# A change to a kernel

A Trainium2 kernel in Tile for eight cores. Each change is traced through the code before it is run; then its result is given, and at the end why.

## The inputs

From the reference program:

~~~python
D_MODEL = 1024
BATCH = 1
SEQ = 1024
DEPTH = 1
GDN_HEADS = 4
GDN_DK = 128
GDN_DV = 128
CONV_WIDTH = 4
GLA_HEADS = 4
GLA_DK = 128
GLA_DV = 256
GLA_GATE_RANK = 16
GLA_TAU = 16.0
CHUNK = 64
D_FF = 4 * D_MODEL
EPS = 1e-6
GDN_QK = GDN_HEADS * GDN_DK
GDN_V = GDN_HEADS * GDN_DV
GLA_QK = GLA_HEADS * GLA_DK
GLA_V = GLA_HEADS * GLA_DV
IN_SPLITS = (GDN_QK, GDN_QK, GDN_V, GDN_V, GDN_HEADS, GDN_HEADS,
             GLA_QK, GLA_QK, GLA_V, GLA_V, GLA_GATE_RANK,
             D_MODEL, D_MODEL)
IN_COLS = sum(IN_SPLITS)
kernel_name = 'hybrid_gdn_gla_sqrelu_sandwich'
_drawn_inputs = setup_float32
def setup_float32(seed: int = 0) -> dict:
    key = jax.random.key(0)
    ks = jax.random.split(key, 20)
    f32 = jnp.float32
    L, D = DEPTH, D_MODEL
    def normal(k, shape, scale):
        return jax.random.normal(k, shape, f32) * scale
    def gain(k, shape):
        return 1.0 + 0.02 * jax.random.normal(k, shape, f32)
    x = jax.random.normal(ks[0], (BATCH, SEQ, D), f32)
    w_in = normal(ks[1], (L, D, IN_COLS), D ** -0.5)
    conv_w = normal(ks[2], (L, CONV_WIDTH, 2 * GDN_QK + GDN_V), CONV_WIDTH ** -0.5)
    a_log = jnp.log(jax.random.uniform(ks[3], (L, GDN_HEADS), f32, 1.0, 16.0))
    dt = jnp.exp(jax.random.uniform(ks[4], (L, GDN_HEADS), f32, np.log(1e-3), np.log(1e-1)))
    dt_bias = dt + jnp.log(-jnp.expm1(-dt))
    gdn_norm = gain(ks[5], (L, GDN_DV))
    gla_gate_w2 = normal(ks[6], (L, GLA_GATE_RANK, GLA_QK), GLA_GATE_RANK ** -0.5)
    gla_gate_b = normal(ks[7], (L, GLA_QK), 0.01)
    gla_norm = gain(ks[8], (L, GLA_DV))
    w_out_a = normal(ks[9], (L, GDN_V, D), GDN_V ** -0.5)
    w_out_b = normal(ks[10], (L, GLA_V, D), GLA_V ** -0.5)
    w_o = normal(ks[11], (L, D, D), D ** -0.5)
    norm_mix_pre = gain(ks[12], (L, D))
    norm_mix_post = gain(ks[13], (L, D))
    norm_mlp_pre = gain(ks[14], (L, D))
    norm_mlp_post = gain(ks[15], (L, D))
    w_mlp_up = normal(ks[16], (L, D, D_FF), D ** -0.5)
    w_mlp_down = normal(ks[17], (L, D_FF, D), D_FF ** -0.5)
    return {'x': x, 'w_in': w_in, 'conv_w': conv_w, 'a_log': a_log, 'dt_bias': dt_bias,
            'gdn_norm': gdn_norm, 'gla_gate_w2': gla_gate_w2, 'gla_gate_b': gla_gate_b,
            'gla_norm': gla_norm, 'w_out_a': w_out_a, 'w_out_b': w_out_b, 'w_o': w_o,
            'norm_mix_pre': norm_mix_pre, 'norm_mix_post': norm_mix_post,
            'norm_mlp_pre': norm_mlp_pre, 'norm_mlp_post': norm_mlp_post,
            'w_mlp_up': w_mlp_up, 'w_mlp_down': w_mlp_down}
def setup_float32(seed=0):
    import zlib
    import numpy as np
    out = dict(_drawn_inputs(seed))
    spreads = {}
    factors = {'gdn_norm': 17.31,
     'gla_gate_b': 8.0,
     'gla_norm': 20.397,
     'norm_mix_post': 3.685,
     'norm_mlp_pre': 13.608,
     'norm_mlp_post': 17.882}
    for name, (base, spread) in spreads.items():
        noise = np.random.default_rng([zlib.crc32(name.encode()), seed]).standard_normal(out[name].shape)
        drawn = base * np.exp(spread * noise) if base else spread * noise
        out[name] = __import__('jax').numpy.asarray(drawn.astype(out[name].dtype))
    for name, factor in factors.items():
        out[name] = (out[name] * factor).astype(out[name].dtype)
    return out
def setup_inputs():
    return {k: jnp.asarray(v).astype(jnp.bfloat16) for k, v in setup_float32(0).items()}
~~~

## The kernel

This version passes the check below. Parts that the changes do not touch are left out, as marked.

~~~python
import numpy as np
import ml_dtypes
from concourse import bass, mybir
from concourse.libnrt import PhysicalAddress, logical_to_physical_core_id
BF = mybir.dt.bfloat16
F32 = mybir.dt.float32
ALU = mybir.AluOpType
ACT = mybir.ActivationFunctionType
P = 128
NEG = -1.0e30
EPS = 1e-6
G4 = ("core_b", "hbm")
def input_shard_spec():
    return {
        "w_mlp_up": (None, None, G4),
        "w_mlp_down": (None, G4, None),
        "gla_gate_w2": (None, None, G4),
        "gla_gate_b": (None, G4),
        "a_log": (None, G4),
        "dt_bias": (None, G4),
    }
def bf16_constants():
    p = np.arange(P)[:, None]
    f = np.arange(P)[None, :]
    blocks = {}
    blocks["ident"] = (p == f) * 1.0
# ... lines 27 to 40 left out
def tail_constants():
    p = np.arange(P)[:, None]
    f = np.arange(P)[None, :]
    x = np.arange(132)[None, :] - 3
    sel = ((x % 4 == 0) & (x // 4 == p % 32)) * 1.0
    return (p // 4 == f // 4).astype(np.float32), sel.astype(ml_dtypes.bfloat16)
def row_constants():
    z, o = np.zeros(P), np.ones(P)
    both = np.stack([o, o])
    dec = np.stack([z, o])
    eye = np.eye(2)
    sgn = np.array([[1.0], [-1.0]])
    reset = (np.arange(512) % P != 0) * 1.0
    mask = np.stack([np.zeros(512), reset])
    return np.concatenate([both, dec, eye, sgn], axis=1).astype(np.float32), mask.astype(ml_dtypes.bfloat16)
def kernel(tc, ins, outs):
# ... lines 57 to 60 left out
    V, S, T, GP, SY = nc.vector, nc.scalar, nc.tensor, nc.gpsimd, nc.sync
# ... lines 62 to 70 left out
    NOSYNC = mybir.DependencyInfo(mybir.DependencyClass.NoSync, mybir.DependencyReason.DATA)
    with tc.sbuf_pool(name="sb", bufs=1) as pool, tc.psum_pool(name="ps", bufs=1) as pp:
        def sb(shape, dt, name, **k):
            return pool.tile(shape, dt, name=name, **k)
        def mm_ps(name, shape=(P, 512), dt=F32):
            return pp.tile(list(shape), dt, name=name, tag="mm", bufs=3)
        def gd_ps(name, shape=(P, 512), dt=F32):
            return pp.tile(list(shape), dt, name=name, tag="gd", bufs=5)
        table = {"load": None, "ops": []}
        def act_phase(set_name):
            p = S.preload_act_table_set(set_name)
            for o in table["ops"]:
                tc.add_manual_dep(p.ins, o, NOSYNC, reason="act table")
            table["load"], table["ops"] = p.ins, []
        def A(out, in_, func, **k):
            i = S.activation(out, in_, func, **k)
            tc.add_manual_dep(i.ins, table["load"].name, NOSYNC, reason="act table")
            table["ops"].append(i.ins.name)
            return i
        def rsqrt_act(out, in_, scale, eps_t, bias=0.0, tmp=None):
            A(tmp, in_, ACT.Ln, bias=eps_t, scale=scale)
            A(out, tmp, ACT.Exp, scale=-0.5, bias=bias)
        LNEXP, SILU = "natural_log_exp_and_others", "silu_and_others"
# ... lines 94 to 101 left out
        r_out = [sb([P, 8, 256], BF, f"r_out{t}") for t in range(4)]
# ... lines 103 to 105 left out
        with cctx as cc:
# ... lines 107 to 110 left out
            def arms():
                for arm in tc.SwitchCoreId([mybir.EngineType.Pool], n=128):
                    me = arm.logical % 8
                    base = arm.logical - me
                    def dst(ap, r, sem):
                        pa = PhysicalAddress.from_phys(
                            logical_to_physical_core_id(base + r, arm.node_id_4, trn_type="TRN2"))
                        return bass.Dst(ap, rid=pa.rid, pnc=pa.pnc, write_sem=sem.sem)
                    yield me, dst
            def scatter4(tile, whole, src, slot):
                sem = sem_of[id(tile)]
                for me, dst in arms():
                    g0, m = me // 4 * 4, me % 4
                    cc.remote_dma_fused([bass.RemoteDMATransfer(
                        dma_engine_mask=0xF << (4 * j), srcs=[src(m, j)],
                        dsts=[dst(slot(m), g0 + j, sem)], alu_op=bass.HOSTGEN_ALU_COPY) for j in range(4)], local_sem=sent)
                posted.append((16, whole))
                cc.wait_inc(sem, 16, acquire=[tile[:]])
            cb = sb([P, carr.shape[1]], BF, "cb")
            cr = sb([2, rarr.shape[1]], F32, "cr")
            def C(n, w=P):
                return cb[:, coff[n]:coff[n] + w]
# ... lines 133 to 197 left out
            def to_f32(src, shape, name):
                t = sb(shape, F32, name)
                GP.tensor_copy(t[:], src)
                return t
# ... lines 202 to 208 left out
            def keep_warm(n, name):
                pw = mm_ps(name)
                for i in range(n):
                    T.matmul(pw[:], zw[:, 0:P], zw[:], start=True, stop=True)
            with tc.manual_schedule(engines={eng.PE, eng.DVE, eng.Activation}):
# ... lines 214 to 218 left out
                def rs(t):
                    rsqrt_act(rsx[:, t:t + 1], ssx[:, t:t + 1], 1.0 / 1024, eps_t, tmp=tmpx[:, t:t + 1])
                def sqv(t):
                    V.scalar_tensor_tensor(ht[t][:], xt[t][:], 1.0, xt[t][:], op0=ALU.mult, op1=ALU.mult, accum_out=ssx[:, t:t + 1])
                def sqa(t):
                    S.activation(ht[t][:], xt[t][:], ACT.Square, accum_out=ssx[:, t:t + 1])
                tps = [gd_ps(f"tp{i}", (P, 2, 512), BF) for i in range(4)]
                def norm(t):
                    V.tensor_scalar(ht[t][:], xt[t][:], rsx[:, t:t + 1], None, op0=ALU.mult)
                    for k in range(8):
                        T.transpose(tps[k // 2][:, k % 2, t * P:(t + 1) * P], ht[t][:, k * P:(k + 1) * P], ident)
# ... lines 230 to 243 left out
                for k in range(8):
                    if k not in (3, 5, 7):
                        V.tensor_scalar(hT[:, k, :], tps[k // 2][:, k % 2, :], wpre_f[:, k:k + 1], None, op0=ALU.mult)
                    else:
                        S.activation(hT[:, k, :], tps[k // 2][:, k % 2, :], ACT.Copy, scale=wpre_f[:, k:k + 1])
# ... lines 249 to 256 left out
                def proj_mm(ps, w, lo, ks, width=P):
                    for k in ks:
                        T.matmul(ps[0:width, :], w[:, k, lo:lo + width], hT[:, k, :], start=(k == 0), stop=(k == 7))
# ... lines 260 to 267 left out
                V.tensor_scalar(rows[0][:], pjs[0:2, :], rc[:, 1:2], r_sgn, op0=ALU.add, op1=ALU.mult)
                V.tensor_scalar(rsx[0:3, 4:5], rsx[0:3, 4:5], flag[0:3, :], None, op0=ALU.mult)
                V.tensor_scalar(hh[:], xh[:], rsx[0:3, 4:5], None, op0=ALU.mult)
                ps1 = mm_ps("pj1")
                proj_mm(ps1, wa[1], 0, range(4))
# ... lines 273 to 286 left out
                def halo(s, ph):
                    for k in range(8):
                        T.matmul(ph[:, 0:3], wa[s][:, k, :], hTh[:, k, :], start=(k == 0), stop=(k == 7))
                    V.tensor_copy(raw[s][:, 0:3], ph[:, 0:3])
                def conv(s, pc, taps=range(4)):
                    for jj in taps:
                        T.matmul(pc[:], dg[:, s * 4 + jj, :], raw[s][:, jj:jj + 512], start=(jj == 0), stop=(jj == 3))
# ... lines 294 to 296 left out
                V.scalar_tensor_tensor(rows[2][:], rows[0][:], 0.0, rows[1][:], op0=ALU.min, op1=ALU.subtract)
                V.tensor_scalar(rows[2][:], rows[2][:], ea[:], None, op0=ALU.mult)
                R = rows[0]
                V.tensor_tensor_scan(R[:], r_mask[0:2, :], rows[2][:], 0.0, op0=ALU.mult, op1=ALU.add)
# ... lines 301 to 308 left out
                sg = sb([P, 512], BF, "sg")
                def sigmoid(i, pc, out=None):
                    if i == 0:
                        A(tf[:], pc[:], ACT.Exp, scale=-1.0)
                    elif i == 1:
                        A(tf[:], tf[:], ACT.Ln, bias=one_t)
                    else:
                        A(out[:], tf[:], ACT.Exp, scale=-1.0)
# ... lines 317 to 329 left out
                gcol = colv[:, 0:8].rearrange("p (c a) -> p c a", a=2)[:, :, 1]
                def dec_mm(pd, sel_, mask, part):
                    if part == 0:
                        T.matmul(pd[:].rearrange("p c t -> p (c t)"), sel_, R[:], start=True, stop=False)
                    else:
                        T.matmul(pd[:], ident, C(mask).unsqueeze(1).broadcast_to((P, 4, P)), start=False, stop=True)
                def dec_sub(i, pd):
                    d = sb([P, 4, P], F32, "dtmp", tag=["vk", "xh"][i])
                    V.tensor_tensor(d[:], pd[:], gcol.unsqueeze(2).broadcast_to((P, 4, P)), op=ALU.subtract)
                    return d
# ... lines 340 to 357 left out
                D = [sb([P, 4, P], BF, f"D{i}") for i in range(2)]
                A(D[0][:], dt0[:], ACT.Exp)
                kq = sb([P, 4, 2, P], BF, "kq")
                aq = sb([P, 4, 2, P], BF, "aq")
                ch4 = lambda t: t[:].rearrange("p (c t) -> p c t", c=4)
                V.tensor_tensor(kq[:, :, 0, :], ch4(qkv[1]), ch4(rn), op=ALU.mult)
                def attn_mm(i, pk):
                    for c in range(4):
                        T.matmul(pk[:, c, :], kq[:, c, 0, :], kq[:, c, i, :], start=True, stop=True)
# ... lines 367 to 375 left out
                for l in range(7):
                    (V if l < 2 else GP).tensor_tensor(cn[:, l, :, :], aq[:, :, 0, :], C(f"lev{l}").unsqueeze(1).broadcast_to((P, 4, P)), op=ALU.mult)
                    if l == 0:
                        XT = sb([P, 4, P], BF, "XT", bufs=2)
# ... lines 380 to 388 left out
                pdc = sb([P, 8], F32, "pdc")
                fl = lambda t: t[:].rearrange("p c t -> p (c t)")
                gk = sb([P, 8, 64], BF, "gk", tag="gk")
                gq = sb([P, 8, 64], BF, "gq")
# ... lines 393 to 403 left out
                H = {}
                def fillers():
# ... lines 406 to 432 left out
                    def pv_mm(pv, t2, t, ks):
                        for k in ks:
                            T.matmul(pv[:, t, :], hT[:, k, (2 * t2 + t) * P:(2 * t2 + t + 1) * P], wv[:, k, :], start=(k == 0), stop=(k == 7))
# ... lines 436 to 490 left out
                    yield
                    sprev = None
                    for c in range(8):
                        h0 = 64 * (c % 2)
# ... lines 495 to 546 left out
                def fill(n=1):
                    for _ in range(n):
                        next(gen, None)
                fill(2)
                pX = gd_ps("pX", (P, 4, P))
# ... lines 552 to 554 left out
                X = sb([P, 4, P], BF, "X", bufs=2)
                hs = [slice(0, 2), slice(2, 4)]
                def evac2(s, out, in_):
                    if s == 0:
                        V.tensor_copy(out, in_)
                    else:
                        S.activation(out, in_, ACT.Copy)
# ... lines 562 to 564 left out
                for l in range(1, 7):
                    M = sb([P, 4, P], BF, "M", bufs=2)
# ... lines 567 to 574 left out
                    fill(1)
                    Xn = sb([P, 4, P], BF, "X", bufs=2) if l < 6 else None
                    XTn = sb([P, 4, P], BF, "XT", bufs=2)
                    def upd(old, lhs, rhs, new, name):
                        pxs = []
                        for s in range(2):
                            px = gd_ps(name, (P, 2, P))
                            if s == 1:
                                T.matmul(px[:], ident, old[:, hs[s], :], start=True, stop=False)
                            for c in range(2):
                                T.matmul(px[:, c, :], lhs[:, 2 * s + c, :], rhs[:, 2 * s + c, :], start=(s == 0), stop=(s == 0 or c == 1))
                            pxs.append(px)
                        V.tensor_tensor(new[:, hs[0], :], pxs[0][:], old[:, hs[0], :], op=ALU.add)
                        S.activation(new[:, hs[1], :], pxs[1][:], ACT.Copy)
# ... lines 589 to 593 left out
                    X, XT = Xn, XTn
                vk = H["vk"]
                uw = sb([P, 4, 2, P], BF, "uw2")
                MT = sb([P, 4, P], BF, "MT", tag="D0")
# ... lines 598 to 615 left out
                Z = sb([P, 4, 2, P], BF, "Z", tag="dg")
                GP.memset(Z[:, 0, 0, :], 0.0)
                GP.tensor_copy(Z[:, 0, 1, :], ident)
                for c in range(4):
# ... lines 620 to 626 left out
                    else:
                        V.tensor_copy(st[:, 0:P], pz[:, 0, :])
                while "state" not in H:
                    fill(1)
                sem = sem_of[id(r_st)]
# ... lines 632 to 642 left out
                def zr_mm(i, ks):
                    w_, lo = ((wr, 0), (wr, P), (wa[3], 0))[i]
                    if i not in pzr:
                        pzr[i] = mm_ps(f"pjr{i}")
                    proj_mm(pzr[i], w_, lo, ks)
                def zr_out(i):
                    gi = (1, 2, 0)[i]
                    A(zr[i][:], pzr[i][:], ACT.Silu)
                    V.tensor_scalar(zr[i][:], zr[i][:], gnw_f[:, gi:gi + 1], None, op0=ALU.mult)
                qd = sb([P, 4, P], BF, "qd")
                GP.tensor_tensor(qd[:], kq[:, :, 1, :], H["egr"][:], op=ALU.mult)
# ... lines 654 to 668 left out
                V.copy_predicated(at[:], C("gmask").bitcast(mybir.dt.uint16).unsqueeze(1).broadcast_to((P, 4, P)), pat[:])
                pg = gd_ps("pg", (P, 3, P))
                for c in range(1, 4):
                    T.matmul(pg[:, c - 1, :], Z[:, c, 1, :], qe[:, c, :], start=True, stop=True)
                S.activation(qg[:, 1:4, :], pg[:], ACT.Copy)
                zr_mm(1, range(4, 8))
                zr_out(1)
                po = gd_ps("po")
                for c in range(4):
                    T.matmul(po[:, c * P:(c + 1) * P], uw[:, c, 0, :], aq[:, c, 1, :], start=(c == 0), stop=False)
                    if c > 0:
                        T.matmul(po[:, c * P:(c + 1) * P], Z[:, c, 0, :], qe[:, c, :], start=False, stop=False)
                pob = [gd_ps("pob0"), gd_ps("pob1")]
                for e in range(2):
                    for t in range(4):
                        o = pob[e][:, t * P:(t + 1) * P]
                        T.matmul(o, vt[:, t, e * P:(e + 1) * P], at[:, t, :], start=(t == 0), stop=False)
                        for c in (2 * t, 2 * t + 1):
                            if c > 0:
                                T.matmul(pob[e][:, c * 64:(c + 1) * 64], sbf[:, c - 1, e * P:(e + 1) * P], qde[:, c, :], start=False, stop=False)
                zr_mm(2, range(8))
                zr_out(2)
                act_phase(LNEXP)
                V.tensor_scalar(sin[:], r_st[:], flag[:], None, op0=ALU.mult)
                for e in range(2):
                    for t in range(4):
                        T.matmul(pob[e][:, t * P:(t + 1) * P], sin[:, P + e * P:P + (e + 1) * P], fl(qgl)[:, t * P:(t + 1) * P], start=False, stop=(t == 3))
                for c in range(4):
                    T.matmul(po[:, c * P:(c + 1) * P], sin[:, 0:P], qg[:, c, :], start=False, stop=(c == 3))
                hTo = sb([P, 8, 4, 32], BF, "hTo", tag="b")
                GP.tensor_copy(hTo[:], hT[:].rearrange("p k (t f) -> p k t f", t=4)[:, :, :, bass.ds(head * 32, 32)])
                tg = sb([P, 4, 512], BF, "tg")
                pgs = {}
                def gate_mm(i, ks):
                    if i not in pgs:
                        pgs[i] = mm_ps(f"pjg{i}")
                    for k in ks:
                        T.matmul(pgs[i][:], hTo[:, k, :, :].rearrange("p t f -> p (t f)"), wg[i][:, k, :], start=(k == 0), stop=(k == 7))
                ya = sb([P, 4, 4, 32], BF, "ya", tag="kdt")
                yb = sb([P, 4, 2, 4, 32], BF, "yb", tag="ax")
                psb, psa = gd_ps("psob"), gd_ps("psoa")
                sqs, gz = [], []
                for i, p_ in enumerate((*pob, po)):
                    sq_ = sb([P, 512], BF, "sq2", tag=["rn", "rn", "sgq2"][i], bufs=[2, 2, 1][i])
                    S.activation(sq_[:], p_[:], ACT.Square)
                    g = sb([P, 512], BF, "gz", tag=["gk", "gq", "qd"][i])
                    V.tensor_tensor(g[:], p_[:], zr[i][:], op=ALU.mult)
                    sqs.append(sq_)
                    gz.append(g)
                gate_mm(2, range(4))
                T.matmul(psb[:], ones, sqs[0][:], start=True, stop=False)
                T.matmul(psb[:], ones, sqs[1][:], start=False, stop=True)
                gate_mm(2, range(4, 6))
                T.matmul(psa[:], ones, sqs[2][:], start=True, stop=True)
                rb = sb([P, 512], BF, "rb", tag="sg")
                ra = sb([P, 512], BF, "ra", tag="M", bufs=2)
                rsqrt_act(rb[:], psb[:], 1.0 / 256, eps_t, tmp=tf[:])
                tfa = sb([P, 512], F32, "tfa", tag="kq")
                rsqrt_act(ra[:], psa[:], 1.0 / 128, eps_t, tmp=tfa[:])
                perm = lambda t: t[:].rearrange("p (t j f) -> p t j f", t=4, j=4)
                for e in range(2):
                    V.tensor_tensor(yb[:, :, e, :, :].rearrange("p j t f -> p t j f"), perm(gz[e]), perm(rb), op=ALU.mult)
                scatter4(r_yb, yb[:], lambda m, j: yb[:, j, :, :, :].rearrange("p e t f -> p (e t f)"),
                         lambda m: r_yb[:, m, :, :].rearrange("p e t -> p (e t)"))
                V.tensor_tensor(ya[:].rearrange("p j t f -> p t j f"), perm(gz[2]), perm(ra), op=ALU.mult)
                scatter4(r_ya, ya[:], lambda m, j: ya[:, j, :, :].rearrange("p t f -> p (t f)"), lambda m: r_ya[:, m, :])
                gate_mm(2, range(6, 8))
                act_phase(SILU)
                for i in (0, 3, 1):
                    gate_mm(i, range(8))
                for i in (2, 0, 3, 1):
                    A(tg[:, i, :], pgs[i][:], ACT.Tanh, scale=0.5)
                act_phase(LNEXP)
                wo = []
                wor = ins["w_o"][0].rearrange("(k p) n -> p k n", p=P)
                for i in range(2):
                    t = sb([P, 4, 1024], BF, f"wo{i}", tag=f"wg{i}")
                    SY.dma_start(out=t[:], in_=wor[:, 4 * i:4 * i + 4, :])
                    wo += [t[:, k, :] for k in range(4)]
                wup = []
                for tag, n in (("cn", 3), ("wa2", 1), ("wa3", 1), ("xg", 1), ("vk", 1), ("kq", 1)):
                    t = sb([P, n, 1024], BF, f"wup_{tag}", tag=tag)
                    SY.dma_start(out=t[:], in_=ins["w_mlp_up"][0].rearrange("(k p) n -> p k n", p=P)[:, len(wup):len(wup) + n, :])
                    wup += [t[:, k, :] for k in range(n)]
                wd = []
                wdr = ins["w_mlp_down"][0].rearrange("(k p) n -> p k n", p=P)
                for i, (tag, n) in enumerate((("wa0", 1), ("wa1", 1), ("wk", 1), ("wq", 1), ("wv", 2), ("wr", 2))):
                    t = sb([P, n, 1024], BF, f"wd{i}", tag=tag)
                    SY.dma_start(out=t[:], in_=wdr[:, len(wd):len(wd) + n, :])
                    wd += [t[:, k, :] for k in range(n)]
                xown, wpost = [], []
                for n in range(2):
                    t = sb([P, 512], BF, f"xown{n}", tag=["egr", "at"][n])
                    for q in range(4):
                        SY.dma_start(out=t[32 * q:32 * q + 32, :], in_=xd[bass.ds(half * 512 + head * 32 + q * 128, 32), n * 512:(n + 1) * 512])
                    xown.append(t)
                for n in range(2):
                    t = sb([P, 512], BF, f"wpost{n}", tag=["ex0", "wg3"][n])
                    SY.dma_start(out=t[:], in_=ins["norm_mix_post"][0:1, n * 512:(n + 1) * 512].broadcast_to((P, 512)))
                    wpost.append(t)
                wpq = sb([P, 256], BF, "wpq", tag="ex2")
                for q in range(4):
                    SY.dma_start(out=wpq[bass.ds(q, 32, step=4), :], in_=ins["norm_mlp_post"][0:1, q * 256:(q + 1) * 256].broadcast_to((32, 256)))
                grp = sb([P, P], F32, "grp", tag="ex3")
                SY.dma_start(out=grp[:], in_=cg_dram[:, :])
                sel4 = sb([P, 132], BF, "sel4", tag="ex1")
                SY.dma_start(out=sel4[:], in_=cs_dram[:, :])
                mgT = sb([P, 8, P], BF, "mgT", tag="dg")
                s8 = sb([P, 12], F32, "s8")
                x2 = sb([P, 1024], F32, "x2", tag="sbf")
                h2 = sb([P, 1024], BF, "h2", tag="vt")
                hc = [slice(0, 512), slice(512, 1024)]
                pmo = [gd_ps("pmo0"), gd_ps("pmo1")]
                mg = [sb([P, 512], BF, f"mg{n}", tag=f"D{n}") for n in range(2)]
                def merge_b(n):
                    pb_ = mm_ps("pb_")
                    for i in range(8):
                        T.matmul(pb_[:], r_yb[:, i // 2, i % 2, :], wob[i][:, n * 512:(n + 1) * 512], start=(i == 0), stop=(i == 7))
                    m2 = sb([P, 512], BF, "m2", tag=["raw2", "qkv2"][n])
                    V.scalar_tensor_tensor(m2[:], tg[:, 2 + n, :], 1.0, pb_[:], op0=ALU.add, op1=ALU.mult)
                    return m2
                def merge_a(n, m2):
                    pa_ = mm_ps("pa_")
                    for i in range(4):
                        T.matmul(pa_[:], r_ya[:, i, :], woa[:, i, n * 512:(n + 1) * 512], start=(i == 0), stop=(i == 3))
                    m1 = sb([P, 512], BF, "m1", tag=f"raw{n}")
                    V.scalar_tensor_tensor(m1[:], tg[:, n, :], 1.0, pa_[:], op0=ALU.add, op1=ALU.mult)
                    V.tensor_tensor(mg[n][:], m1[:], m2[:], op=ALU.add)
                def flip(n):
                    pt = gd_ps("ptm", (P, 4, P), BF)
                    for k in range(4):
                        T.transpose(pt[:, k, :], mg[n][:, k * P:(k + 1) * P], ident)
                    S.activation(mgT[:, 4 * n:4 * n + 4, :], pt[:], ACT.Copy)
                def wo_mm(ks, ns):
                    for k in ks:
                        for n in ns:
                            T.matmul(pmo[n][:], mgT[:, k, :], wo[k][:, n * 512:(n + 1) * 512], start=(k == 0), stop=(k == 7))
                m2 = merge_b(0)
                merge_a(0, m2)
                m2 = merge_b(1)
                flip(0)
                merge_a(1, m2)
                wo_mm(range(4), (0, 1))
                flip(1)
                wo_mm(range(4, 8), (0,))
                wo_mm(range(4, 8), (1,))
                keep_warm(8, "warm1")
                for n in range(2):
                    S.activation(h2[:, hc[n]], pmo[n][:], ACT.Square, scale=0.5, accum_out=s8[:, n:n + 1])
                    V.tensor_tensor(x2[:, hc[n]], pmo[n][:], wpost[n][:], op=ALU.mult)
                V.tensor_tensor(s8[:, 2:3], s8[:, 0:1], s8[:, 1:2], op=ALU.add)
                rsqrt_act(s8[:, 4:5], s8[:, 2:3], 1.0 / 1024, eps_t, bias=lnh_t, tmp=s8[:, 3:4])
                h2T = [sb([P, 4, P], BF, f"h2T{n}", tag=f"qkv{n}") for n in range(2)]
                pts = []
                for n in range(2):
                    V.scalar_tensor_tensor(h2[:, hc[n]], x2[:, hc[n]], s8[:, 4:5], xown[n][:], op0=ALU.mult, op1=ALU.add)
                    pt = gd_ps("pth", (P, 4, P), BF)
                    for k in range(4):
                        T.transpose(pt[:, k, :], h2[:, (4 * n + k) * P:(4 * n + k + 1) * P], ident)
                    pts.append(pt)
                for n in range(2):
                    V.tensor_tensor(h2T[n][:], pts[n][:], pre[:, 1, 4 * n:4 * n + 4].unsqueeze(2).broadcast_to((P, 4, P)), op=ALU.mult)
                    sem = sem_of[id(r_h2[n])]
                    for me, dst in arms():
                        g0, m = me // 4 * 4, me % 4
                        cc.remote_dma_fused([bass.RemoteDMATransfer(
                            dma_engine_mask=0xFFFF, srcs=[h2T[n][:]],
                            dsts=[dst(r_h2[n][:, (m - j - 1) % 4, :, :], g0 + j, sem) for j in range(4) if j != m],
                            alu_op=bass.HOSTGEN_ALU_COPY)], local_sem=sent)
                    posted.append((16, h2T[n][:]))
                    cc.wait_inc(sem, 48, acquire=[r_h2[n][:]])
                x2d = nc.dram_tensor("x2d", [P, 1024], F32)
                x2q = sb([P, 4, 256], F32, "x2q", tag="wg2")
                for n in range(2):
                    V.scalar_tensor_tensor(x2[:, hc[n]], x2[:, hc[n]], s8[:, 4:5], xown[n][:], op0=ALU.mult, op1=ALU.add)
                SY.dma_start(out=x2d[:, :], in_=x2[:])
                SY.dma_start(out=x2q[:], in_=x2d[:, :].flatten().rearrange("(t p c) -> p t c", t=4, c=256))
                fin = sb([P, 16], F32, "fin", tag="sc")
                fs, rsf, epsq, ssx2 = (fin[:, 4 * i:4 * i + 4] for i in range(4))
            uT = sb([P, 8, 4, 4, 32], BF, "uT", tag="hT")
            ob = sb([P, 4, 256], BF, "ob", tag="b")
            gf = sb([P, 4, 256], F32, "gf", tag="tg")
            ov = outs[0][0].flatten().rearrange("(h t j p c) -> t h p j c", h=2, t=4, j=4, p=P)
            def finish_mm(t):
                pf = gd_ps("pf", (P, 256))
                for q in range(4):
                    T.matmul(pf[:], sel4[:, 3 - q:131 - q], r_rs[t][q], start=(q == 0), stop=(q == 3))
                S.activation(ob[:, t, :], pf[:], ACT.Square, accum_out=fs[:, t:t + 1])
                V.tensor_tensor(gf[:, t, :], pf[:], wpq[:], op=ALU.mult)
            def finish_tile(t):
                ps = gd_ps("pfs", (P, 1))
                T.matmul(ps[:], grp[:], fs[:, t:t + 1], start=True, stop=True)
                rsqrt_act(rsf[:, t:t + 1], ps[:], 1.0 / 1024, epsq[:, t:t + 1], tmp=rsf[:, t:t + 1])
                V.scalar_tensor_tensor(ob[:, t, :], gf[:, t, :], rsf[:, t:t + 1], x2q[:, t, :], op0=ALU.mult, op1=ALU.add)
            def share_tile(t):
                inc = cc.remote_dma_broadcast_einops(r_out[t][:], ob[:, t, :], remote_sem=sem_out[t], repeat="R p f -> S p R f", local_sem=sent)
                posted.append((nc.gpsimd.remote_dma_broadcast_local_sem_inc, ob[:, t, :]))
                cc.wait_inc(sem_out[t], inc, acquire=[r_out[t][:]])
                for h in range(2):
                    SY.dma_start(out=ov[t][h], in_=r_out[t][:, 4 * h:4 * h + 4, :])
            def down(t, n, part, mid=None):
                pdn = mm_ps("pdn")
                for f in range(8):
                    if f == 5 and mid is not None:
                        mid()
                    T.matmul(pdn[:], uT[:, f, t, :, :].rearrange("p s f -> p (s f)"), wd[f][:, n * 512:(n + 1) * 512], start=(f == 0), stop=(f == 7))
                if (t, n) == (3, 1):
                    V.tensor_copy(part[:, 512:736], pdn[:, 0:224])
                    S.activation(part[:, 736:1024], pdn[:, 224:512], ACT.Copy)
                elif n == 0:
                    V.tensor_copy(part[:, hc[n]], pdn[:])
                else:
                    S.activation(part[:, hc[n]], pdn[:], ACT.Copy)
            def send_part(t, part, cols, tile, own_cols):
                def piece(m, j):
                    s = (j - m - 1) % 4
                    return part[32 * s:32 * s + 32, cols]
                scatter4(tile, part[:, cols], piece, lambda m: tile[32 * m:32 * m + 32, own_cols])
            with tc.manual_schedule(engines={eng.PE, eng.DVE, eng.Activation, eng.Pool}):
                for f4 in range(2):
                    pu = gd_ps(f"puo{f4}", (P, 4, P))
                    for f in range(4):
                        fo = (4 * f4 + f) * P
                        for k in range(8):
                            T.matmul(pu[:, f, :], wup[k][:, fo:fo + P], h2T[k // 4][:, k % 4, :], start=(k == 0), stop=(k == 7))
                    rl = sb([P, 4, P], BF, "rlo", tag="X", bufs=2)
                    S.activation(rl[:], pu[:], ACT.Relu)
                    rv = rl[:].rearrange("p k (t f) -> p k t f", t=4)
                    V.tensor_tensor(uT[:, 4 * f4:4 * f4 + 4, :, 3, :], rv, rv, op=ALU.mult)
                for f in range(8):
                    pu = mm_ps("pur", (P, 3, P))
                    for k in range(8):
                        T.matmul(pu[:], wup[k][:, f * P:(f + 1) * P], r_h2[k // 4][:, :, k % 4, :], start=(k == 0), stop=(k == 7))
                    rl = sb([P, 3, P], BF, "rl", tag="M", bufs=2)
                    S.activation(rl[:], pu[:], ACT.Relu)
                    rv = rl[:].rearrange("p s (t f) -> p s t f", t=4)
                    V.tensor_tensor(uT[:, f, :, 0:3, :].rearrange("p t s f -> p s t f"), rv, rv, op=ALU.mult)
                    if 2 <= f < 6:
                        S.activation(ob[:, f - 2, :], x2q[:, f - 2, :], ACT.Square, accum_out=ssx2[:, f - 2:f - 1])
                    elif f == 6:
                        pe_ = gd_ps("peps", (P, 4))
                        T.matmul(pe_[:], grp[:], ssx2, start=True, stop=True)
                        V.tensor_scalar(rsf, pe_[:], 1.0 / 1024, EPS, op0=ALU.mult, op1=ALU.add)
                        V.tensor_tensor(epsq, rsf, rsf, op=ALU.mult)
                        V.tensor_scalar(epsq, epsq, EPS, None, op0=ALU.mult)
                mids = {(1, 1): lambda: finish_mm(0), (2, 0): lambda: finish_tile(0), (2, 1): lambda: finish_mm(1),
                        (3, 0): lambda: finish_tile(1), (3, 1): lambda: finish_mm(2)}
                for t in range(4):
                    part = sb([P, 1024], BF, "part", tag=f"x{t}")
                    for n in range(2):
                        down(t, n, part, mids.get((t, n)))
                        if n == 0 and t >= 2:
                            share_tile(t - 2)
                        if t == 3:
                            send_part(t, part, hc[n], r_rs3[n], slice(0, 512))
                    if t < 3:
                        send_part(t, part, slice(0, 1024), r_rsw[t], slice(0, 1024))
                finish_tile(2)
                share_tile(2)
                finish_mm(3)
                finish_tile(3)
                share_tile(3)
                cc.wait_inc(sent, sum(n for n, _ in posted), acquire_for_writing=[a for _, a in posted], block_collective=True)
~~~

## The check

Each version is built for the chip and then run in the instruction-level simulator with its race detector on. The run must end, and the outputs must be finite and agree with the reference within bounds. A version can fail by a data race, a semaphore race, a deadlock, NaN or inf, wrong values, a read of memory that it has not written, or a refusal by the build. The simulator fills memory that was never written with NaN and refuses most reads of bytes that still belong to an earlier tile. Tile gives a tile its slot at its first write; tiles of one tag take their slots in the order in which the code first writes them, while other ready work may be reordered; a deadlock over slots is found when the kernel is built. The race detector takes semaphore waits and drains, with what follows from them, as order. Queue order serves between TensorE's matmuls and transposes, except in the row-tile case below; on another engine it does not order a compute instruction's write after an earlier compute instruction's read, whatever the distance. It also counts as data races, when nothing orders them, two engines on one PSUM bank and 32-partition quadrant, reads included; two matmuls from different row tiles of one tiling mode into one bank and quadrant; and two Pool instructions in which different Q7 cores both read or both write the same 16 partitions, the cores being counted from each operand's start partition. A wait on an engine's compute instruction covers its earlier compute instructions. Most reads of SBUF or PSUM bytes last written under another tensor's name are refused, padding included.

## Change 1, to the kernel above

~~~diff
--- before.py
+++ after.py
@@ -866,11 +866,11 @@
                 cc.wait_inc(sem_out[t], inc, acquire=[r_out[t][:]])
                 for h in range(2):
                     SY.dma_start(out=ov[t][h], in_=r_out[t][:, 4 * h:4 * h + 4, :])
-            def down(t, n, part, mid=None):
+            def down(t, n, part, mids):
                 pdn = mm_ps("pdn")
                 for f in range(8):
-                    if f == 5 and mid is not None:
-                        mid()
+                    if (t, n, f) in mids:
+                        mids[t, n, f]()
                     T.matmul(pdn[:], uT[:, f, t, :, :].rearrange("p s f -> p (s f)"), wd[f][:, n * 512:(n + 1) * 512], start=(f == 0), stop=(f == 7))
                 if (t, n) == (3, 1):
                     V.tensor_copy(part[:, 512:736], pdn[:, 0:224])
@@ -911,20 +911,22 @@
                         V.tensor_scalar(rsf, pe_[:], 1.0 / 1024, EPS, op0=ALU.mult, op1=ALU.add)
                         V.tensor_tensor(epsq, rsf, rsf, op=ALU.mult)
                         V.tensor_scalar(epsq, epsq, EPS, None, op0=ALU.mult)
-                mids = {(1, 1): lambda: finish_mm(0), (2, 0): lambda: finish_tile(0), (2, 1): lambda: finish_mm(1),
-                        (3, 0): lambda: finish_tile(1), (3, 1): lambda: finish_mm(2)}
+                mids = {(1, 1, 4): lambda: finish_mm(0), (2, 0, 2): lambda: finish_tile(0), (2, 1, 4): lambda: finish_mm(1),
+                        (3, 0, 1): lambda: finish_tile(1), (3, 1, 2): lambda: finish_mm(2), (3, 1, 6): lambda: finish_tile(2)}
                 for t in range(4):
                     part = sb([P, 1024], BF, "part", tag=f"x{t}")
                     for n in range(2):
-                        down(t, n, part, mids.get((t, n)))
-                        if n == 0 and t >= 2:
-                            share_tile(t - 2)
+                        down(t, n, part, mids)
+                        if (t, n) == (3, 1):
+                            share_tile(2)
                         if t == 3:
                             send_part(t, part, hc[n], r_rs3[n], slice(0, 512))
+                        if (t, n) == (2, 0):
+                            share_tile(0)
                     if t < 3:
                         send_part(t, part, slice(0, 1024), r_rsw[t], slice(0, 1024))
-                finish_tile(2)
-                share_tile(2)
+                    if t == 2:
+                        share_tile(1)
                 finish_mm(3)
                 finish_tile(3)
                 share_tile(3)
~~~

### Trace

1. The diff, hunk by hunk.
 - `down(t, n, part, mids)`: callbacks are now keyed by `(t, n, f)`, and several may fall in one call. It touches PSUM tag "mm" (`pdn`) and whatever the callbacks use on tag "gd".
 - `mids`: `finish_mm(0)` at (1,1,4), `finish_tile(0)` at (2,0,2), `finish_mm(1)` at (2,1,4), `finish_tile(1)` at (3,0,1), `finish_mm(2)` at (3,1,2), and new `finish_tile(2)` at (3,1,6). These touch `ob`, `gf`, `fs`, `rsf`, `r_rs`.
 - Main loop: `share_tile(0)` comes after `down(2,0)`, and `share_tile(2)` after `down(3,1)` but before `send_part` of (3,1). `share_tile(1)` comes after `send_part` of t = 2. The old calls go. These touch `sem_out[t]`, `sent`, `r_out[t]`, `ob`.

2. The new keys. In `down`, `if (t, n, f) in mids` runs for f = 0..7. First trips (0,0) and (0,1) find no key. Trip (1,1) runs `finish_mm(0)` before matmul f = 4. Trip (3,1) runs two callbacks, before f = 2 and f = 6. Each key lies within range and is met once. The dictionary is passed positionally by the only call shown. `finish_tile(3)` and `finish_mm(3)` stay after the loop. This hunk closes.

3. PSUM slots. `pdn` holds one of three "mm" banks while a callback runs. `pf` is (P, 256) F32, 1 KiB in one bank, and `pfs` is one column in another; both are tag "gd" with five slots. In the last trip (3,1), `pf` of tile 2 is written before f = 2 and `pfs` of tile 2 before f = 6. No `gd` tile is waiting for a reader that comes later than its successor by five. Could starting `pf` inside the open `pdn` group clear that group's bits? The PSUM page of the Trainium skill confines `first_mm` clearing to the output's own bank and quadrants, and two live tiles have separate banks. Closed.

4. Are the received partial sums there? `finish_mm(t)` reads `r_rs[t][q]`. `send_part(0)` runs at the end of t = 0, before (1,1,4). `send_part(1)` runs at the end of t = 1, before (2,1,4), and `send_part(2)` at the end of t = 2, before (3,1,2). `scatter4` ends with `cc.wait_inc(sem, 16, acquire=[tile[:]])`, so each acquire precedes its reader. The binding of `r_rs` to `r_rsw` is left out; the order of the calls is as stated.

5. Could cores wait on one another in a ring? On every core `finish_mm(2)` needs the peers' `send_part(2)`, which comes before any core's (3,1,2). `share_tile(2)` now precedes `send_part` of (3,1) on Pool. Its source comes from `finish_tile(2)` at (3,1,6), which depends only on the tile-2 sums, not on the (3,1) part. `finish_mm(3)` follows both `send_part` calls of t = 3. No ring shows.

6. Tile 0 on its three steps. Writers of `ob[:, 0, :]`: the Square with `accum_out=ssx2` in the up loop, then `S.activation(ob[:, t, :], pf[:], ACT.Square, accum_out=fs[:, t:t + 1])` at (1,1,4), then the final `V.scalar_tensor_tensor(ob[:, t, :], gf[:, t, :], rsf...` at (2,0,2). `share_tile(0)` comes after `down(2,0)` returns, hence after f = 7. The order is write, write, write, send. Good.

7. Tile 2. `finish_mm(2)` at (3,1,2), `finish_tile(2)` at (3,1,6), and `share_tile(2)` after `down(3,1)`. The order holds.

8. Tile 1. `finish_mm(1)` at (2,1,4) leaves the square of `pf` in `ob[:, 1, :]`. When t = 2 ends, `send_part(2, ...)` runs and then `if t == 2: share_tile(1)`. `finish_tile(1)` sits at (3,0,1), in the next trip of t. So the broadcast `cc.remote_dma_broadcast_einops(r_out[t][:], ob[:, t, :], ...)` is written in the program before the instruction that makes the result. Before the change `finish_tile(1)` ran within `down(3,0)` and `share_tile(1)` followed it, so the two have been swapped. Does a dependency pull the send behind the later write? Dependencies follow program order: the send reads what was last written, the Square from `finish_mm(1)`. The bytes are written, so no unwritten-memory read arises.

9. The consequence in values. `r_out[1]` receives squares of bf16 size instead of the normalised sum with `x2q`, and `SY.dma_start(out=ov[t][h], in_=r_out[t]...` stores them for t = 1. `share_tile(1)` is not called again. A quarter of the rows is wrong, though finite.

10. The consequence in order. `finish_tile(1)` on Vector now writes `ob[:, 1, :]` after a remote DMA from those bytes has been posted. What tells Vector that the DMA has finished reading? The DMA's local completion is counted on `sent`, and the only wait on `sent` shown is the last line, `cc.wait_inc(sent, sum(...), acquire_for_writing=[a for _, a in posted], ...)`, which comes after that write. The wait on `sem_out[1]` acquires `r_out[1]` only, not `ob`. A wait on the Pool instruction would show the DMA posted, not its reads done; the DMA page says only the full completion increment shows the transfer has landed. The other sources that the shown code puts in `posted` (`yb`, `ya`, `h2T`, the `part` tiles, the other `ob` slices) are not rewritten in the shown code after posting, so this write is the first of its kind there.

11. Does timing keep them apart? Nothing in time is an order for the detector. The chain from posting to write is a one-column matmul, Ln, Exp and one Vector instruction, while the skill gives a DMA a fixed cost near 2 µs. Overlap is likely in fact as well. Whether the builder adds a hidden wait on `sent` for such a write is not visible in the printed lines; the explicit `acquire_for_writing` list speaks against it.

12. Weighing. Tile 1's send precedes its final write. That gives an unordered Vector write against the DMA's read of `ob[:, 1, :]` during the run, and wrong rows at the comparison after the run. The race is met first. If the builder did order the write, wrong values would remain. The forecast is a failure as a data race, with wrong values as the second possibility.

Verdict before the run: it fails with a data race (chance of passing: 2 in 100).

### Result

The version failed with a data race.

~~~text
concourse.bass_interp.WorkerRaceCondition: Worker process crashed during simulation: 4 (exit code 1), 5 (exit code 1), 6 (exit code 1), 7 (exit code 1), 8 (exit code 1)
Worker 4 raised bass_rust.RaceCondition: Single-core race (core 3)
WRITE(ob_1900) without proper synchronization with prior op READ(ob_1900) that updates collective_14_88 to 152, but this WRITE only waited on collective_14_88 >= 0. The prior op reads the source of core 3's remote-DMA group 10: 1 of 8 directions arrived; core 3 semaphore 112: arrival value 6, this WRITE is ordered after 0 (semaphore values counted in increments since the start of the program).
Prior Instruction I-2557 :  PL RemoteDMABroadcastHostgenTriggerAnt out=[dt.bfloat16@r_out1_119_set:[[2048, 128], [1, 2048]]] in=[dt.bfloat16@ob_1900_set+256:[[1024, 128], [1, 256]]] contiguous_bytes=512 remote_sem=112 remote_sem_name=collective_11_88 local_sem_update=SyncUpdate(sync_type='semaphore', id=115, ant_name='collective_14_88', update_mode='sem-add-imm', update_value=16, update_reg=None) src_stride_d=0 src_stride_i=262144 src_stride_j=0 dst_stride_s=512 dst_stride_i=262144 dst_stride_j=0 dim_i=128 dim_j=1 dst_shared=False cce=0 cce_dtype=0 replica_group_size=8 port_peer_only=False  la [cut]
Current Instruction I-2568 : DVE TensorScalarPtr wait:S[Activation_88]>=125 out=[dt.bfloat16@ob_1900_set+256:[[1024, 128], [1, 256]]] in=[dt.float32@gf_1901_set+256:[[1024, 128], [1, 256]], dt.float32@fin_1897_set+5:[[16, 128], [1, 1]], dt.float32@x2q_1892_set+256:[[1024, 128], [1, 256]]] op0=AluOpType.mult reverse0=False op1=AluOpType.add reverse1=False apply_transpose=False is_tensor_scalar_addr=False is_scalar_tensor_tensor=True is_tensor_tensor_scan=False negate_second_output=False  update:S[DVE_88]++1 layer=timed_kernel
Prior Instruction Traceback:
File "kernel.py", line 929, in kernel
share_tile(1)
File "kernel.py", line 864, in share_tile
[cut]
~~~

## Trying a fix

Steps 8 and 10 found this fault. I-2557 is `share_tile(1)`, reading `ob_1900_set+256`, the start of `ob[:, 1, :]`. I-2568 is the write of `finish_tile(1)`. It waited for `collective_14_88` (`sent`) at 0; the read brings that to 152. The send must follow that write.

~~~diff
--- before.py
+++ after.py
@@ -918,6 +918,6 @@
                     for n in range(2):
                         down(t, n, part, mids)
-                        if (t, n) == (3, 1):
-                            share_tile(2)
+                        if t == 3:
+                            share_tile(n + 1)
                         if t == 3:
                             send_part(t, part, hc[n], r_rs3[n], slice(0, 512))
@@ -926,6 +926,4 @@
                     if t < 3:
                         send_part(t, part, slice(0, 1024), r_rsw[t], slice(0, 1024))
-                    if t == 2:
-                        share_tile(1)
                 finish_mm(3)
                 finish_tile(3)
~~~

`share_tile(1)` now follows `down(3, 0)`, whose key (3,0,1) makes the final `ob[:, 1, :]`. That write precedes the send, and nothing rewrites the slice. Tile 2 keeps its early finish and send. Each tile is still shared once, so the total on `sent` is unchanged. The risk is a fault behind the first, at key (3,1,6) or in sending tile 2 before the last part; the printed dependencies show none. Chance of passing: 93 in 100.

The patched version passed the check.

The run confirms that sending tile 1 after its last write clears the reported race and that the outputs agree with the reference; the patched version was not run on a chip. The patch cures the fault. It gives up the place of `share_tile(1)` at the end of t = 2 and puts that call back after `down(3, 0)`, where it stood before the change. The early key (3, 1, 6) and the send of tile 2 stay, and the shown code has no other place to mend.

## Why change 1 failed

The change writes `share_tile(1)` at the end of t = 2, while `finish_tile(1)` makes the final `ob[:, 1, :]` only at key (3, 0, 1). `cc.wait_inc` by default orders this core's later accesses to the buffers it names, and no such wait names `ob` between the post and the write. Before the change `share_tile(t - 2)` followed `down(3, 0)`, behind the last write. A chip would be harmed: even a push that has read its source before the write begins carries the Square left by `finish_mm(1)` (not run).

The trace in hindsight. The forecast was right. Step 8 decided it by setting (3,0,1) against `if t == 2: share_tile(1)`; step 10 named the wait that is missing. The result settles step 11's doubt about a hidden wait on `sent`: there was none. Step 11's claim that overlap is "likely in fact" rests on a timing guess, and its chain leaves out the f = 0 matmul of `down(3, 0)`, which stands before `finish_tile(1)`; step 4 leaned on the unseen binding of `r_rs`. The wrong rows of steps 8 and 9 were not reached by the failing run; the patched version lacks them, since its tile 1 is sent after `finish_tile(1)`.

To carry over. When compute callbacks are re-keyed and their sends moved in separate places, list for each tile the trip of its last source write and the trip of its send, and check that the send follows the write whose value it must carry. Check also that no write follows the post without a wait that shows the source has been read, such as one on the send's local count; that wait alone would not mend a send of the wrong value.
